# A change to a kernel

A Trainium2 kernel in raw Bass. Each change is traced through the code before it is run; then its result is given, and at the end why.

## The inputs

From the reference program:

~~~python
D_MODEL = 1024
BATCH = 1
SEQ = 256
DEPTH = 1
FOURIER_GROUPS = 4
FOURIER_GROUP_DIM = 128
D_FOURIER = FOURIER_GROUPS * FOURIER_GROUP_DIM
D_CONV = D_MODEL
CONV_WIDTH = 3
N_BRANCHES = 2
D_IN_PROJ = D_FOURIER + 3 * D_CONV + N_BRANCHES * D_MODEL
N_EXPERTS = 16
EC_CAPACITY = 2
D_EXPERT = 2048
N_MOD = 6
RMS_EPS = 1e-6
HEAD_DIM = 64
NSA_HEADS = 8
NSA_KV_GROUPS = 2
NSA_HPG = NSA_HEADS // NSA_KV_GROUPS
NSA_WIDTH = NSA_HEADS * HEAD_DIM
NSA_KV_WIDTH = NSA_KV_GROUPS * HEAD_DIM
CMP_LEN = 32
CMP_STRIDE = 16
CMP_HIDDEN = 2 * HEAD_DIM
SLC_BLOCK = 64
SLC_TOPN = 16
WINDOW = 512
MOBA_HEADS = 8
MOBA_WIDTH = MOBA_HEADS * HEAD_DIM
MOBA_BLOCK = 256
MOBA_TOPK = 3
TOTAL_HEADS = NSA_HEADS + MOBA_HEADS
Q_CHUNK = 32
COL_WIDTHS = (NSA_WIDTH, 6 * NSA_KV_WIDTH, 3 * NSA_HEADS, NSA_WIDTH, 3 * MOBA_WIDTH, MOBA_WIDTH, 2 * D_MODEL)
IN_COLS = NSA_WIDTH + 6 * NSA_KV_WIDTH + 3 * NSA_HEADS + NSA_WIDTH + 3 * MOBA_WIDTH + MOBA_WIDTH + 2 * D_MODEL
DEPTH_3 = 2
def setup_inputs(seed=0):
    out = dict(first_inputs(seed))
    for name, value in second_inputs(seed + 1).items():
        if name != "x":
            out[name + "_2"] = value
    for name, value in third_inputs(seed + 2).items():
        if name != "x":
            out[name + "_3"] = value
    return out
def setup_inputs(seed=0):
    import zlib
    import numpy as np
    out = dict(_drawn_inputs(seed))
    spreads = {}
    factors = {'g_norm_mix': 3.807,
     'b_gate': 8.0,
     'g_norm_moe': 5.534,
     'b_router': 8.0,
     'cmp_pe_k_2': 8.0,
     'na_rpb_3': 6.211,
     'diff_lambda_3': 6.296,
     'diff_subln_3': 2.78,
     'mla_q_norm_3': 8.0,
     'mla_kv_norm_3': 8.0}
    for name, (base, spread) in spreads.items():
        noise = np.random.default_rng([zlib.crc32(name.encode()), seed]).standard_normal(out[name].shape)
        drawn = base * np.exp(spread * noise) if base else spread * noise
        out[name] = __import__('jax').numpy.asarray(drawn.astype(out[name].dtype))
    for name, factor in factors.items():
        out[name] = (out[name] * factor).astype(out[name].dtype)
    return out
~~~

## The kernel

This version passes the check below. Parts that the changes do not touch are left out, as marked.

~~~python
import math
from contextlib import ExitStack
import numpy as np
import concourse.bass as bass
from concourse import mybir
ALU = mybir.AluOpType
ACT = mybir.ActivationFunctionType
AX_X = mybir.AxisListType.X
F32 = mybir.dt.float32
F32R = mybir.dt.float32r
P = 128
T = 256
TT = T // P
D = 1024
KT = D // P
# ... lines 16 to 23 left out
NHEAD = 16
HD = 64
NCMP = (T - 32) // 16 + 1
# ... lines 27 to 33 stand in the diff
NA_SPAN = T // GRID_W
REL = 2 * T
NAREL = 2 * GRID_W
# ... lines 37 to 43 left out
def build_constants():
# ... lines 45 to 67 left out
    mult = sum(((np.abs(rel) <= w // 2) & (rel % d == 0)).astype(np.int64) for w, d in NDIL)
    add = np.zeros((P, REL))
# ... lines 70 to 83 left out
    return kept, at, dft, np.concatenate([tri, slots], axis=1).astype(np.float32), \
        np.concatenate([hot, add], axis=1).astype(np.float32)
def slope(i):
# ... lines 87 to 94 stand in the diff
          + names("qb", 2) + names("kb", 2) + names("vb", 2) + names("zb", 2)
          + names("mA", 4) + names("mB", 4) + names("yt", 4)
          + ["wa0", "wa1", "wb0", "wb1", "wa2", "wa3", "wb2", "wb3"] + names("wo2_", 4))
AT = {n: i for i, n in enumerate(PIECES)}
LP = (names("n4_", 4) + ["qa0", "ka0", "va0", "qb0", "kb0", "vb0", "vc0", "cq", "ckv", "kr", "qc0", "kc0", "cqT", "ckvT"]
      + names("uq", 2) + names("ukv", 2) + names("qm", 2) + names("km", 2) + names("mix", 4) + names("wo3_", 4)
      + names("n5_", 4) + names("gu", 22) + names("down", 4))
assert len(AT) == len(PIECES)
# ... lines 103 to 109 stand in the diff
UAT = {n: i for i, n in enumerate(UNITS)}
U2AT = {n: i for i, n in enumerate(UNITS2)}
L3 = names("win", 6) + names("wo", 2) + names("gu", 11) + names("dn", 6)
L3AT = {n: i for i, n in enumerate(L3)}
# ... lines 114 to 123 left out
for _i, _n in enumerate(_rest):
# ... lines 125 to 134 left out
LAST = {UAT[f"ada{i}"]: AT[f"ada{i}"] for i in range(12)}
LAST[UAT["win0"]] = AT["uf1"]
for _i in range(10):
    LAST[UAT[f"win{_i + 1}"]] = AT[("v", "b", "c", "ga", "gb")[_i // 2] + str(2 * (_i % 2) + 1)]
for _n in ("wf", "wc", "wo"):
    for _i in range(2):
        LAST[UAT[f"{_n}{_i}"]] = AT[f"{_n}{2 * _i + 1}"]
LAST2 = ({U2AT[u]: AT[p] for u, p in (("qa", "qa1"), ("kv", "vs"), ("kvwg", "vcn"), ("w1", "hk"), ("za", "za1"),
                                         ("qb", "qb1"), ("kb", "kb1"), ("vb", "vb1"), ("zb", "zb1"),
                                         ("mg0", "mA1"), ("mg1", "mA3"), ("mg2", "mB1"), ("mg3", "mB3"),
                                         ("ab0", "wb1"), ("ab1", "wb3"), ("wo2_0", "wo2_1"), ("wo2_1", "wo2_3"))})
CH1 = [(f"uf{h}", UAT["win0"], KT, 512, 256 * h, 256, 0, f"uf{h}") for h in range(2)]
for _b, _n in enumerate(("v", "b", "c", "ga", "gb")):
    CH1 += [(f"{_n}{h}", UAT["win1"] + 2 * _b + h // 2, KT, 512, 256 * (h % 2), 256, 0, f"{_n}{h}") for h in range(4)]
for _n, _k in (("wf", 4), ("wc", KT), ("wo", KT)):
    CH1 += [(f"{_n}{h}", UAT[f"{_n}{h // 2}"], _k, 512, 256 * (h % 2), 256, 0, f"{_n}{h}") for h in range(4)]
CH2 = [(f"qa{h}", U2AT["qa"], KT, 512, 256 * h, 256, 0, f"qa{h}") for h in range(2)]
CH2 += [("kc", U2AT["kv"], KT, 512, 0, 256, 0, "kc"), ("ksvs", U2AT["kv"], KT, 512, 256, 256, 0, "vs"),
        ("kwvw", U2AT["kvwg"], KT, 280, 0, 256, 0, "vw"), ("gnsa", U2AT["kvwg"], KT, 280, 256, 24, 0, "gnsa")]
CH2 += [(f"{n}{h}", U2AT[n], KT, 512, 256 * h, 256, 0, f"{n}{h}") for n in ("za", "qb", "kb", "vb", "zb") for h in range(2)]
# ... lines 155 to 159 left out
CH3 = [(n, i // 2, KT, 512, 256 * (i % 2), 256, 0, n)
       for i, n in enumerate(("qa0", "ka0", "va0", "qb0", "kb0", "vb0", "vc0", "cq"))]
# ... lines 162 to 175 left out
for _i, _n in enumerate(_tail):
# ... lines 177 to 191 left out
def program(nc, a, cst_at, out):
    with ExitStack() as ctx:
        def sb(name, cols, parts=P):
            return ctx.enter_context(nc.sbuf_tensor(name, [parts, cols], F32))[:, :]
        def sem(name):
            return ctx.enter_context(nc.semaphore(name))
        def dram(name, shape):
            return nc.dram_tensor(name, shape, F32, kind="Internal").ap()
        def twice(name, cols):
            with nc.sbuf_tensor(name, [P, cols], F32) as t:
                t = t[:, :]
            return t, ctx.enter_context(nc.sbuf_tensor(name + "_r", [P, cols], F32R))[:, :]
        ring, ring_r = twice("ring", RINGM * SLOT)
# ... lines 205 to 207 left out
        vec1 = sb("vec1", 112)
# ... lines 209 to 212 left out
        psum = ctx.enter_context(nc.psum_tensor("psum", [P, 8, 512], F32))[:, :, :]
# ... lines 214 to 218 left out
        ident, ones = K("ident"), K("ones")
        class Place:
            def __init__(self, at):
                self.at = at
            def __call__(self, n):
                self.at += n
                assert self.at <= ARENA, self.at
                return arena[:, self.at - n:self.at]
        pl = Place(0)
        gate_m, gate_f, gbc = pl(D), pl(D), pl(D)
        tri = pl(TT * T).rearrange("p (k t) -> p k t", k=TT)
# ... lines 230 to 236 stand in the diff
        b_at = pl.at
        bT = pl(KT * T).rearrange("p (k t) -> p k t", k=KT)
        convH, convL = R(v_at, KT, 1)[:, 0], R(b_at, KT, 1)[:, 0]
        ga_at = pl.at
        gaT = pl(KT * T).rearrange("p (k t) -> p k t", k=KT)
        gbT = pl(KT * T).rearrange("p (k t) -> p k t", k=KT)
        Bcs = gbT.rearrange("p (g h) t -> p g (h t)", g=4)
        fmR = R(pl.at, 4)
        pl(2 * 4 * T)
        dfts = pl(TT * 2 * T).rearrange("p (k n) -> p k n", k=TT)
        dftg = pl(2 * P).rearrange("p (c n) -> p c n", c=2)
        vrow = pl(2 * P).rearrange("p (c n) -> p c n", c=2)
# ... lines 249 to 257 stand in the diff
        xn1 = vT.rearrange("p k t -> p (k t)").rearrange("p (t d) -> p t d", t=TT)
        mtmp = uf.rearrange("p t n -> p (t n)")
# ... lines 260 to 318 left out
        v3 = p3(3 * TT * T).rearrange("p (c t n) -> p c t n", c=3, t=TT)
# ... lines 320 to 346 left out
        mod = small(48)
        Am, Bm, Af = small(8), small(8), small(8)
# ... lines 349 to 355 left out
        subg = small(LAYERS * HD).rearrange("p (l n) -> p l n", l=LAYERS)
# ... lines 357 to 373 left out
        g_free = [sem(f"g_free{i}") for i in range(4)]
        in_x, in_cst, in_vec, in_b1 = sem("in_x"), sem("in_cst"), sem("in_vec"), sem("in_b1")
# ... lines 376 to 381 left out
        mod_mm = sem("mod_mm")
# ... lines 383 to 399 left out
        in_t5, in_na, in_fin, in_lam = sem("in_t5"), sem("in_na"), sem("in_fin"), sem("in_lam")
        in_rel, rel_st, rel_rep, rel_na = sem("in_rel"), sem("rel_st"), sem("rel_rep"), sem("rel_na")
# ... lines 402 to 413 left out
        def chunk(blk, c):
            _, n, kt, width, c0, cols, at, _ = (CH1, CH2, CH3)[blk][c]
# ... lines 416 to 429 left out
        def piece(eng, i, l=None):
            if l is None:
                eng.wait_ge(g_ready, i + 1)
            else:
                eng.wait_ge(g3_ready, l * LPN + (i + 1))
        def bank_free(eng, i, l=None):
            if i >= 4:
                if l is None:
                    eng.wait_ge(g_free[i % 4], i // 4)
                else:
                    eng.wait_ge(g3_free[i % 4], l * (LPN // 4) + i // 4)
        def taken(eng, *idx, l=None):
            for i in sorted({i % 4: i for i in sorted(idx)}.values()):
                if l is None:
                    eng.wait_ge(g_free[i % 4], i // 4 + 1)
                else:
                    eng.wait_ge(g3_free[i % 4], l * (LPN // 4) + (i // 4 + 1))
        def G(i):
            return psum[:, i % 4, :]
# ... lines 449 to 470 left out
        class High(Splitter):
            def split(self, c, i):
# ... lines 473 to 485 left out
                nc.scalar.copy(high[:, k, :], w[:, k, :]).then_inc(c_high[blk], 1)
# ... lines 487 to 527 left out
            return dict(q=qaT[part_, h // 2, qs], k=kk[part_, g, 0:nk], widths=[P] * (t + 1), dist=dist,
                        slope=slope(2 * h), v=[vv[:, u, g * HD:g * HD + HD] for u in range(t + 1)],
                        out=out_, coef=gn[:, t, 8 * i + h:8 * i + h + 1], first=False)
# ... lines 531 to 557 stand in the diff
                for dst, src in moves:
                    sp.dma_start(dst, src).then_inc(w_ready[n % RING], 16)
            def cols(w, c0, n, kt=KT):
# ... lines 561 to 569 stand in the diff
                    sp.dma_start(dfts, a["c_dft"][:, 0:TT * 2 * T].rearrange("p (k n) -> p k n", k=TT)).then_inc(in_b1, 16)
# ... lines 571 to 579 stand in the diff
            for nm, w in (("wc", "w_conv_out"), ("wo", "w_o")):
                for i in range(2):
                    n = UAT[f"{nm}{i}"]
                    unit(n, (dst(n, KT, 512), cols(a[w], 512 * i, 512)))
# ... lines 584 to 586 left out
            def expert_unit(e, i):
# ... lines 588 to 594 left out
                sp.dma_start(d, src).then_inc(wm_ready[i % RINGM], 16)
            for i in [(N_MOE + j) % RING for j in range(RING)] + [RING]:
                prev = max(n for n in range(N_MOE) if n % RING == i) if i < RING else N_MOE - 1
                sp.wait_ge(g_ready, LAST[prev] + 1)
                expert_unit(0, i)
            with sp.Fori(0, NE - 1) as e:
                for i in range(RINGM, UPE):
                    sp.wait_ge(e_unit, e * UPE + (i - RINGM + 1))
                    expert_unit(e, i)
                for i in range(RINGM):
                    sp.wait_ge(e_unit, e * UPE + (i + RINGM + 1))
                    expert_unit(e + 1, i)
            for i in range(RINGM, UPE):
                sp.wait_ge(e_unit, (NE - 1) * UPE + (i - RINGM + 1))
                expert_unit(NE - 1, i)
            def unit2(name, *moves):
                n = U2AT[name]
                if n < RING:
                    sp.wait_ge(e_unit, (NE - 1) * UPE + RINGM + n + 1)
                else:
                    sp.wait_ge(g_ready, LAST2[n - RING] + 1)
                for d, src in moves:
                    sp.dma_start(d, src).then_inc(w2_ready[n % RING], 16)
# ... lines 618 to 639 left out
            for l in range(LAYERS):
                def unit3(name, *moves):
                    n = L3AT[name]
                    if n < RING and l == 0:
                        prev = max(m for m in LAST2 if m % RING == n)
                        sp.wait_ge(g_ready, LAST2[prev] + 1)
                    else:
                        m, ll = (n - RING, l) if n >= RING else (n + len(L3) - RING, l - 1)
                        if m in LAST3:
                            sp.wait_ge(g3_ready, ll * LPN + LAST3[m] + 1)
                        else:
                            sp.wait_ge(w3_dn, ll * 10 + 2 * (m - L3AT["dn0"]) + 2)
                    for d, src in moves:
                        sp.dma_start(d, src).then_inc(w3_ready[n % RING], 16)
# ... lines 654 to 663 left out
                if l == 0:
                    sp.wait_ge(x4_done, 1)
                    sp.wait_ge(rel_rep, 16)
                    for h in range(8):
                        for t in range(TT):
                            o = T - 1 - t * P
                            src = t5_rep[h, o:o + P * (REL - 1)].rearrange("(q w) -> q w", w=REL - 1)[:, 0:T]
                            sp.dma_start(t5b[:, h, t, :], src).then_inc(in_t5, 16)
# ... lines 672 to 682 left out
            sp.wait_ge(y_out, 2)
            sp.dma_start(out.rearrange("b (t p) d -> p (b t) d", p=P), x).then_inc(s_out, 16)
            sp.wait_ge(s_out, 16)
        @block.gpsimd
        def _(pool):
            nc.gpsimd.memset(neghalf, -0.5).then_inc(consts_set, 1)
            nc.gpsimd.memset(csil.rearrange("p k n -> p (k n)"), 0.0).then_inc(consts_set, 1)
# ... lines 690 to 692 left out
            def rstd_of(k):
                pool.wait_ge(n_sq, 2 * k + 2)
                nc.gpsimd.tensor_scalar(rstd, ssq, 1.0 / D, EPS, ALU.mult, ALU.add).then_inc(n_ms, 1)
# ... lines 696 to 713 left out
            pool.dma_start(t5_rep[:, 0:P * REL].rearrange("r (q n) -> r q n", q=P),
                           t5_row.unsqueeze(1).broadcast_to([8, P, REL])).then_inc(rel_rep, 16)
# ... lines 716 to 718 left out
            pool.dma_start(brow, a["b_router"].partition_broadcast(P).squeeze(1)).then_inc(in_route, 16)
# ... lines 720 to 723 left out
            pool.dma_start(gbc, a["norm_post_2"].partition_broadcast(P).squeeze(1)).then_inc(in_post, 16)
# ... lines 725 to 753 left out
            pool.dma_start(gbc, a["final_norm_3"].unsqueeze(0).partition_broadcast(P).squeeze(1)).then_inc(in_fin, 16)
            roots(rstd, ssq, [(0, 2, D)], n3_sq, n3_ms, LAYERS * 4 + 2, LAYERS * 2 + 1).then_inc(n3_rstd, 1)
        @block.scalar
        def _(act):
            def squares(xn, src=x, sq=n_sq, done=None):
                for t in range(TT):
                    if done is not None:
# ... lines 761 to 766 stand in the diff
            act.wait_ge(in_x, 16)
# ... lines 768 to 779 stand in the diff
                high.ahead(C1AT[f"uf{i - AT['uf0']}"])
                piece(act, i)
                h = i - AT["uf0"]
                nc.scalar.copy(uf[:, :, 256 * h:256 * h + 256],
                               G(i).rearrange("p (t n) -> p t n", t=TT)).then_inc(g_free[i % 4], 1)
            for g in range(4):
                i = AT[f"dfta{g}"]
                piece(act, i)
                nc.scalar.copy(Bcs[:, g, :], G(i)).then_inc(g_free[i % 4], 1)
            for nm, dstT in (("v", vT), ("b", bT)):
                for h in range(4):
                    i = AT[f"{nm}{h}"]
                    high.ahead(C1AT[f"{nm}{h}"])
# ... lines 793 to 800 stand in the diff
                    high.ahead(C1AT[f"{nm}{h}"])
                    piece(act, i)
                    for m in range(2):
                        k = 2 * h + m
# ... lines 805 to 810 stand in the diff
            act.wait_ge(x1_done, 4)
            act.wait_ge(n_rstd, 1)
# ... lines 813 to 818 left out
            for h in range(4):
                i = AT[f"h2n{h}"]
                piece(act, i)
                nc.scalar.copy(h2n[:, h // 2, 512 * (h % 2):512 * (h % 2) + 512], G(i)).then_inc(g_free[i % 4], 1)
            with act.Fori(0, NE) as e:
                act.wait_ge(e_unit, e * UPE + 4)
                nc.scalar.activation(sil, psum[:, 0, :], ACT.Silu).then_inc(e_sil, 1)
                act.wait_ge(e_hTp, e + 1)
                nc.scalar.copy(hT.rearrange("p s n -> p (s n)"), psum[:, 3, :]).then_inc(e_hT, 1)
                act.wait_ge(e_unit, e * UPE + UPE)
                nc.scalar.copy(ysb, psum[:, 2, 0:T]).then_inc(e_y, 1)
# ... lines 830 to 867 left out
            def probs_of(j, J, turned, used, probs, base=0, pbuf=pbuf):
# ... lines 869 to 874 left out
                nc.scalar.copy(d, psum[0:w[0], 6, 0:len(w) * P]).then_inc(probs, 1)
# ... lines 876 to 976 left out
        def _(pe):
            def mm(o, l, r, s=True, e=True):
                return nc.tensor.matmul(o, l, r, start=s, stop=e)
            def unit(n):
                pe.wait_ge(w_ready[n % RING], landed(n))
            def ready(o, l):
                return o.then_inc(g_ready if l is None else g3_ready, 1)
# ... lines 984 to 990 left out
            def split_ready(blk, name, l):
                c = (C1AT, C2AT, C3AT)[blk][name]
                pe.wait_ge(c_low[blk], (0 if l is None else l * (2 * len(CH3))) + 2 * (c + 1))
# ... lines 994 to 1036 left out
            pe.wait_ge(in_vec, 16 * 13)
            pe.wait_ge(in_cst, 16)
            nc.tensor.transpose(psum[:, 5, 0:112], vrow[0:112, 0, :], ident[0:112, 0:112])
            nc.tensor.transpose(psum[:, 5, 128:206], vrow[0:78, 1, :], ident[0:78, 0:78]).then_inc(v_used, 1)
            pe.wait_ge(in_rel, 48)
            mm(psum[0:8, 7, :], t5tab[0:32, :], t5hot[0:32, :]).then_inc(v_used, 1)
            pe.wait_ge(rel_src, 1)
            pe.wait_ge(c_act, 1)
            def mod_second(u):
# ... lines 1046 to 1059 stand in the diff
                w = slot(n).rearrange("p (k c) -> p k c", k=KT)
                for k in range(2):
# ... lines 1062 to 1070 stand in the diff
            pe.wait_ge(n_xn, 1)
            turn_x(AT["n1_0"], xn1)
            for h in range(2):
                rows3(AT[f"uf{h}"], 0, f"uf{h}", xs, first=AT["n1_0"] if h == 0 else None)
            taken(pe, AT["uf0"], AT["uf1"])
            pe.wait_ge(in_b1, 16 * 4)
            for g in range(4):
                i = AT[f"dfta{g}"]
                bank_free(pe, i)
                for k in range(TT):
                    o = mm(G(i), uf[:, k, g * P:g * P + P], dfts[:, k, :], k == 0, k == 1)
                o.then_inc(g_ready, 1)
            for h in range(2):
                i = AT[f"dftb{h}"]
                bank_free(pe, i)
                for m in range(2):
                    g = 2 * h + m
                    taken(pe, AT[f"dfta{g}"])
# ... lines 1089 to 1097 stand in the diff
            pe.wait_ge(conv_done, 4)
            for h in range(4):
                cols3(AT[f"wc{h}"], 0, f"wc{h}", (convH, convL))
            for h in range(4):
                rows3(AT[f"wo{h}"], 0, f"wo{h}", xs, counted=z_done if h == 0 else None)
# ... lines 1103 to 1206 left out
            mm(G(i)[:, 0:2 * NCMP], w[:, 0:P], hk[:, 0, 0:2 * NCMP]).then_inc(g_ready, 1)
# ... lines 1208 to 1212 left out
            def scores(j, J, s_, m_, base=0):
                if j >= 2:
                    pe.wait_ge(m_, base + (j - 1))
                mm(psum[:, 4 + j % 2, 0:sum(J["widths"])], J["q"], J["k"]).then_inc(s_, 1)
# ... lines 1217 to 1226 left out
            def values(j, J, p_, d_, o_, base=0, pbuf=pbuf):
                pe.wait_ge(p_, base + (j + 1))
                if j >= 1:
                    pe.wait_ge(d_, base + j)
                n = len(J["widths"])
                for i, w in enumerate(J["widths"]):
                    o = mm(psum[:, 7, 0:HD], pbuf[0:w, j % 2, i * P:i * P + P], J["v"][i], i == 0, i == n - 1)
                o.then_inc(o_, 1)
# ... lines 1235 to 1270 left out
            with pe.Fori(0, LAYERS) as l:
# ... lines 1272 to 1277 left out
                win = ("qa0", "ka0", "va0", "qb0", "kb0", "vb0", "qc0", "kc0", "vc0", "cq")
# ... lines 1279 to 1361 left out
        def _(dve):
# ... lines 1363 to 1370 left out
            def modulated(first, A, B, l=None, whole=None):
                for h in range(4):
# ... lines 1373 to 1385 left out
                    o.then_inc((g_free if l is None else g3_free)[i % 4], 1)
# ... lines 1387 to 1395 left out
            v.tensor_copy(vec2, psum[:, 5, 128:206]).then_inc(v_cols, 1)
            dve.wait_ge(v_used, 2)
            dve.wait_ge(in_rel, 48)
            v.scalar_tensor_tensor(t5vec[0:8, :], psum[0:8, 7, :], -1.0, diladd[0:8, :], ALU.mult,
                                   ALU.add).then_inc(rel_src, 1)
            dve.wait_ge(in_lam, 32)
            lr = lamraw.rearrange("p l (a b n) -> p l a b n", a=2, b=2)
            for l in range(LAYERS):
                v.tensor_tensor(lamprod[:, l, :, :], lr[:, l, :, 0, :], lr[:, l, :, 1, :], ALU.mult)
                v.tensor_scalar(subg[:, l, :], subg[:, l, :], 1.0 - LAM_INIT[l], None, ALU.mult)
            v.drain()
            v.tensor_reduce(lamsum, lamprod.rearrange("p l c n -> p (l c) n"), AX_X, ALU.add).then_inc(lam_s, 1)
# ... lines 1408 to 1410 left out
            for l in range(LAYERS):
                v.tensor_tensor(lamneg[:, l:l + 1], lamexp[:, 2 * l + 1:2 * l + 2], lamexp[:, 2 * l:2 * l + 1], ALU.subtract)
# ... lines 1413 to 1429 stand in the diff
                low.half(0, i)
            modulated(AT["n1_0"], Am, mod[:, 0:8])
            low.ahead(-1)
            for h in range(2):
                low.ahead(C1AT[f"uf{h}"])
            for h in range(2):
                i = AT[f"dftb{h}"]
                piece(dve, i)
                parts(pair(G(i)), (fmR[:, 0], fmR[:, 1]), slice(2 * h, 2 * h + 2)).then_inc(g_free[i % 4], 1)
# ... lines 1439 to 1444 stand in the diff
                piece(dve, i)
                if h == 0:
# ... lines 1447 to 1449 left out
                v.tensor_tensor(cv[:, 2 * h:2 * h + 2, 1:T + 1], pair(G(i)), vT[:, 2 * h:2 * h + 2, :],
                                ALU.mult).then_inc(g_free[i % 4], 1)
                v.drain()
                w = [vec1[:, 72 + 8 * j + 2 * h:74 + 8 * j + 2 * h] for j in range(3)]
                for m in range(2):
                    v.tensor_scalar(mtmp[:, m * T:m * T + T], cv[:, 2 * h + m, 0:T], w[0][:, m:m + 1], None, ALU.mult)
                for j in (1, 2):
                    v.drain()
                    for m in range(2):
                        v.scalar_tensor_tensor(mtmp[:, m * T:m * T + T], cv[:, 2 * h + m, j:T + j], w[j][:, m:m + 1],
                                               mtmp[:, m * T:m * T + T], ALU.mult, ALU.add)
# ... lines 1461 to 1463 left out
                v.drain()
                parts(temp(h), (convH, convL), slice(2 * h, 2 * h + 2)).then_inc(conv_done, 1)
# ... lines 1466 to 1471 stand in the diff
                    piece(dve, i)
                    if h == 0:
                        for j in range(4):
                            taken(dve, AT[("ga" if nm == "wf" else "gb") + str(j)])
                    g = gate[:, 2 * h:2 * h + 2, :]
                    v.tensor_tensor(g, pair(G(i)), g, ALU.mult).then_inc(g_free[i % 4], 1)
                    if nm == "wc":
# ... lines 1479 to 1484 left out
            for h in range(4):
# ... lines 1486 to 1490 left out
                v.tensor_tensor(mt, G(i).rearrange("p (t n) -> p t n", t=TT),
                                gate_m[:, c].unsqueeze(1).broadcast_to([P, TT, 256]), ALU.mult).then_inc(g_free[i % 4], 1)
                v.drain()
                v.tensor_tensor(x[:, :, c], x[:, :, c], mt, ALU.add).then_inc(x1_done, 1)
# ... lines 1495 to 1500 left out
            v.tensor_tensor(lg, G(i)[:, 0:TT * NE].rearrange("p (t e) -> p t e", t=TT),
                            brow.unsqueeze(1).broadcast_to([P, TT, NE]), ALU.add).then_inc(g_free[i % 4], 1)
# ... lines 1503 to 1512 left out
            v.tensor_copy(work[0:NE, :], G(i)[0:NE, 0:T]).then_inc(g_free[i % 4], 1)
# ... lines 1514 to 1522 left out
            v.tensor_copy(maskn, G(i)[:, 0:TT * NE].rearrange("p (t e) -> p t e", t=TT)).then_inc(g_free[i % 4], 1)
# ... lines 1524 to 1526 left out
            v.scalar_tensor_tensor(posm, maskn, -1000.0, G(i)[:, 0:TT * NE].rearrange("p (t e) -> p t e", t=TT),
                                   ALU.mult, ALU.add).then_inc(g_free[i % 4], 1)
# ... lines 1529 to 1542 left out
            with dve.Fori(0, NE) as e:
# ... lines 1544 to 1548 left out
                v.tensor_copy(xeT.rearrange("p k c -> p (k c)"), psum[:, 3, 0:KT * CAP]).then_inc(e_xe, 1)
                dve.wait_ge(e_selTp, e + 1)
                v.tensor_copy(selT, psum[:, 2, 0:T]).then_inc(e_selT, 1)
                dve.wait_ge(e_sil, e + 1)
                dve.wait_ge(e_unit, e * UPE + 8)
                v.tensor_tensor(gu, sil, psum[:, 1, :], ALU.mult).then_inc(e_gu, 1)
# ... lines 1555 to 1560 left out
            for t in range(TT):
                v.tensor_tensor(acc[:, t, :], acc[:, t, :], gate_f, ALU.mult)
                v.drain()
                v.tensor_tensor(x[:, t, :], x[:, t, :], acc[:, t, :], ALU.add).then_inc(x2_done, 1)
# ... lines 1565 to 1576 left out
            def doubled(name, d):
# ... lines 1578 to 1582 left out
                o.then_inc(g_free[i % 4], 1)
# ... lines 1584 to 1589 left out
            o.then_inc(g_free[i % 4], 1)
# ... lines 1591 to 1610 left out
            def least(j, J, s_, t_, m_, base=0, sbuf=sbuf):
# ... lines 1612 to 1624 left out
                else:
                    v.memset(spare[:, j:j + 1], 0.0)
                    v.tensor_tensor_reduce(sbuf[:, b, 0:nk], scored, J["bias"], 1.0, 3e38,
                                           ALU.add, ALU.min, jmin[:, b:b + 1]).then_inc(m_, 1)
            def finish(j, J, x_, o_, d_, base=0):
# ... lines 1630 to 1637 left out
                if J["first"]:
                    v.tensor_scalar(J["out"], psum[:, 7, 0:HD], jrec[:, b:b + 1], None, ALU.mult).then_inc(d_, 1)
                else:
                    v.scalar_tensor_tensor(J["out"], psum[:, 7, 0:HD], jrec[:, b:b + 1], J["out"],
                                           ALU.mult, ALU.add).then_inc(d_, 1)
# ... lines 1643 to 1658 left out
            for h in range(4):
                i = AT[f"yt{h}"]
                piece(dve, i)
                parts(pair(G(i)), (yR[:, 0], yR[:, 1]), slice(2 * h, 2 * h + 2)).then_inc(g_free[i % 4], 1)
            low.ahead(C2AT["mB3"])
            for q in range(2):
                for nm, gate in (("wa", mAT), ("wb", mBT)):
                    for h in (2 * q, 2 * q + 1):
                        i = AT[f"{nm}{h}"]
                        piece(dve, i)
                        if h == 0:
                            dve.wait_ge(merge_done, 1 if nm == "wa" else 2)
                        g = gate[:, 2 * h:2 * h + 2, :]
                        v.tensor_tensor(g, pair(G(i)), g, ALU.mult).then_inc(g_free[i % 4], 1)
# ... lines 1673 to 1686 left out
            v.tensor_tensor(x, x, mixn, ALU.add).then_inc(x4_done, 1)
# ... lines 1688 to 1694 left out
            def head_squares():
# ... lines 1696 to 1698 left out
                v.tensor_reduce(hstat[:, 0:8], hsq.rearrange("p t h n -> p (t h) n"), AX_X, ALU.add).then_inc(d_sq, 1)
# ... lines 1700 to 1708 left out
            with dve.Fori(0, LAYERS) as l:
# ... lines 1710 to 1726 left out
                for kind, n in PLAN3:
# ... lines 1728 to 1759 left out
                    elif n == "uq1":
# ... lines 1761 to 1768 left out
                        v.tensor_tensor(x2, rp[:, 2, :, :, :], rp[:, 3, :, :, :], ALU.add).then_inc(rope_q, 1)
                    elif n == "ukv1":
# ... lines 1771 to 1777 left out
                        v.tensor_tensor(kcat[:, :, :, 80:96], wide[2], wide[3], ALU.add).then_inc(rope_k, 1)
# ... lines 1779 to 1785 left out
                for h in range(4):
# ... lines 1787 to 1789 left out
                    v.tensor_tensor(x[:, :, c], G(i).rearrange("p (t n) -> p t n", t=TT), x[:, :, c],
                                    ALU.add).then_inc(g3_free[i % 4], 1)
# ... lines 1792 to 1808 left out
                for q in range(4):
# ... lines 1810 to 1812 left out
                    v.tensor_tensor(xs, G(i), xs, ALU.add).then_inc(g3_free[i % 4], 1)
# ... lines 1814 to 1819 left out
INPUTS = ["x", "c", "w_ada", "b_ada", "g_norm_mix", "w_in", "b_gate", "w_fourier", "w_conv", "w_conv_out", "w_o",
          "g_norm_moe", "w_router", "b_router", "w_gate_e", "w_up_e", "w_down_e", "g_final", "norm_pre_2", "w_in_2",
          "cmp_pe_k_2", "cmp_w1_k_2", "cmp_w2_k_2", "cmp_pe_v_2", "cmp_w1_v_2", "cmp_w2_v_2", "w_branch_a_2",
          "w_branch_b_2", "w_o_2", "norm_post_2", "attn_norm_3", "w_in_3", "na_rpb_3", "diff_lambda_3",
          "diff_subln_3", "mla_q_norm_3", "w_uq_3", "mla_kv_norm_3", "w_ukv_3", "t5_table_3", "w_o_3", "ffn_norm_3",
          "w_gate_3", "w_up_3", "w_down_3", "final_norm_3"]
# ... lines 1826 to 1832 stand in the diff
    handles = {n: nc.dram_tensor("in_" + n, v.shape, mybir.dt.from_np(v.dtype), kind="ExternalInput").ap()
               for n, v in arrays.items()}
# ... lines 1835 to 1838 left out
~~~

## The check

Each version is built for the chip and then run in the instruction-level simulator with its race detector on. The run must end, and the outputs must be finite and agree with the reference within bounds. A version can fail by a data race, a semaphore race, a deadlock, NaN or inf, wrong values, a read of memory that it has not written, or a refusal by the build. The simulator fills memory that was never written with NaN and refuses most reads of bytes that still belong to an earlier tile. The race detector takes semaphore waits and drains, with what follows from them, as order. Queue order serves between TensorE's matmuls and transposes, except in the row-tile case below; on another engine it does not order a compute instruction's write after an earlier compute instruction's read, whatever the distance. It also counts as data races, when nothing orders them, two engines on one PSUM bank and 32-partition quadrant, reads included; two matmuls from different row tiles of one tiling mode into one bank and quadrant; and two Pool instructions in which different Q7 cores both read or both write the same 16 partitions, the cores being counted from each operand's start partition. A wait on an engine's compute instruction covers its earlier compute instructions. Most reads of SBUF or PSUM bytes last written under another tensor's name are refused, padding included.

## Change 1, to the kernel above

~~~diff
--- before.py
+++ after.py
@@ -27,7 +27,7 @@
 DFF = ((8 * D + 3 * 256 - 1) // (3 * 256)) * 256
 FT = DFF // P
 LAYERS = 2
-ARENA = 19728
+ARENA = 21800
 GATE_UNITS = (4, 5, 10, 11)
 NDIL = ((128, 1), (512, 4), (2048, 16))
 GRID_W, NA_ROWS, NA_COLS = 64, 8, 16
@@ -87,8 +87,19 @@
     return float(np.float32(2.0 ** (-8.0 * (i + 1) / NHEAD)))
 def names(prefix, n):
     return [f"{prefix}{i}" for i in range(n)]
-PIECES = (names("ada", 12) + names("n1_", 4) + names("uf", 2) + names("dfta", 4) + names("dftb", 2)
-          + names("v", 4) + names("b", 4) + names("c", 4) + names("ga", 4) + names("gb", 4)
+ADA_FIRST = (2, 3, 0, 1)
+ADA_AFTER = {"v1": 4, "v3": 5, "b1": 8, "b3": 9, "c1": 6, "c3": 7, "ga1": 10, "ga3": 11}
+ADA_ORDER = ADA_FIRST + tuple(ADA_AFTER.values())
+ADA_AT = {u: i for i, u in enumerate(ADA_ORDER)}
+def with_ada(pieces):
+    out = []
+    for n in pieces:
+        out.append(n)
+        if n in ADA_AFTER:
+            out.append(f"ada{ADA_AFTER[n]}")
+    return out
+PIECES = ([f"ada{u}" for u in ADA_FIRST] + names("n1_", 4) + names("uf", 2) + names("dfta", 4) + names("dftb", 2)
+          + with_ada(names("v", 4) + names("b", 4) + names("c", 4) + names("ga", 4) + names("gb", 4))
           + names("wf", 4) + names("wc", 4) + names("wo", 4) + names("n2_", 4)
           + ["rt"] + names("h2n", 4) + ["pt", "mk", "pos"]
           + names("n3_", 4) + names("qa", 2) + ["kc", "ks", "vs", "kw", "vw", "gnsa", "za0", "hk", "za1", "kcT", "vcn"]
@@ -103,7 +114,13 @@
 LAT = {n: i for i, n in enumerate(LP)}
 LPN = len(LP)
 assert LPN % 4 == 0
-UNITS = (names("ada", 12) + names("win", 11) + names("wf", 2) + names("wc", 2) + names("wo", 2))
+UNITS = [f"ada{u}" for u in ADA_FIRST] + ["win0"]
+for _i in range(1, 11):
+    UNITS.append(f"win{_i}")
+    _n = ("v", "b", "c", "ga", "gb")[(_i - 1) // 2] + str(2 * ((_i - 1) % 2) + 1)
+    if _n in ADA_AFTER:
+        UNITS.append(f"ada{ADA_AFTER[_n]}")
+UNITS += names("wf", 2) + names("wc", 2) + names("wo", 2)
 N_MOE = len(UNITS)
 UPE = 12
 UNITS2 = ["qa", "kv", "kvwg", "w1", "za", "qb", "kb", "vb", "zb"] + names("mg", 4) + names("ab", 2) + names("wo2_", 2)
@@ -230,7 +247,6 @@
         slot_id = pl(NE * CAP).rearrange("p (e c) -> p e c", e=NE)
         base1 = pl.at
         uf = pl(TT * 512).rearrange("p (t n) -> p t n", t=TT)
-        part = uf
         v_at = pl.at
         vT = pl(KT * T).rearrange("p (k t) -> p k t", k=KT)
         cv = pl(KT * (T + 2)).rearrange("p (k t) -> p k t", k=KT)
@@ -249,9 +265,10 @@
         t5tab = pl(8)
         t5vec = pl(REL)
         narow = pl(NAREL)
+        part = pl(2 * 512).rearrange("p (t n) -> p t n", t=2)
+        csil = pl(KT * 32).rearrange("p (k n) -> p k n", k=KT)
         early = Place(ga_at)
         t5hot, diladd = early(REL), early(REL)
-        csil = early(KT * 32).rearrange("p (k n) -> p k n", k=KT)
         lamraw = early(LAYERS * P).rearrange("p (l n) -> p l n", l=LAYERS)
         lamprod = early(LAYERS * 2 * 32).rearrange("p (l c n) -> p l c n", l=LAYERS, c=2)
         assert early.at <= ga_at + KT * T
@@ -531,27 +548,7 @@
         block = ctx.enter_context(nc.Block())
         @block.sync
         def _(sp):
-            sp.dma_start(vrow[0:48, 0, :], a["b_ada"].rearrange("l (r n) -> (l r) n", n=P)).then_inc(in_vec, 16)
-            for r0, n, t in ((48, 8, a["g_norm_mix"]), (56, 8, a["g_norm_moe"]), (64, 8, a["c"]),
-                             (88, 8, None), (96, 16, a["b_gate"])):
-                if t is not None:
-                    sp.dma_start(vrow[r0:r0 + n, 0, :], t.rearrange("l (r n) -> (l r) n", n=P)).then_inc(in_vec, 16)
-            sp.dma_start(vrow[72:96, 0, :], a["w_conv"].rearrange("l w (r n) -> (l w r) n", n=P)).then_inc(in_vec, 16)
-            r0 = 0
-            for t in ("norm_pre_2", "attn_norm_3", "ffn_norm_3", "mla_q_norm_3", "mla_kv_norm_3"):
-                v = a[t].rearrange("l (r n) -> (l r) n", n=P)
-                sp.dma_start(vrow[r0:r0 + v.shape[0], 1, :], v).then_inc(in_vec, 16)
-                r0 += v.shape[0]
-            for t in ("cmp_pe_k_2", "cmp_pe_v_2"):
-                sp.dma_start(vrow[r0:r0 + 16, 1, :], a[t].rearrange("l (r c) d -> (l r) (c d)", c=2)).then_inc(in_vec, 16)
-                r0 += 16
-            sp.dma_start(t5tab[0:32, :], a["t5_table_3"]).then_inc(in_rel, 16)
-            sp.dma_start(t5hot[0:32, :], a["c_rel"][0:32, 0:REL]).then_inc(in_rel, 16)
-            sp.dma_start(diladd[0:8, :], a["c_rel"][0:8, REL:2 * REL]).then_inc(in_rel, 16)
-            sp.dma_start(lamraw, a["diff_lambda_3"].rearrange("l c n -> l (c n)").partition_broadcast(P)).then_inc(in_lam, 16)
-            sp.dma_start(subg, a["diff_subln_3"].partition_broadcast(P)).then_inc(in_lam, 16)
             sp.dma_start(cst, a["c_kept"]).then_inc(in_cst, 16)
-            sp.dma_start(x, a["x"].rearrange("b (t p) d -> p (b t) d", p=P)).then_inc(in_x, 16)
             def unit(n, *moves):
                 if n >= RING:
                     sp.wait_ge(g_ready, LAST[n - RING] + 1)
@@ -561,9 +558,18 @@
                 return w.rearrange("l (k p) n -> p (l k) n", p=P)[:, 0:kt, c0:c0 + n]
             def dst(n, kt, c, at=0):
                 return slot(n)[:, at:at + kt * c].rearrange("p (k c) -> p k c", k=kt)
-            for i in range(12):
-                n = UAT[f"ada{i}"]
-                unit(n, (dst(n, KT, 512), cols(a["w_ada"], 512 * i, 512)))
+            def ada(u):
+                n = UAT[f"ada{u}"]
+                unit(n, (dst(n, KT, 512), cols(a["w_ada"], 512 * u, 512)))
+            def win(i):
+                n = UAT[f"win{i}"]
+                unit(n, (dst(n, KT, 512), cols(a["w_in"], 512 * i, 512)))
+            for u in ADA_FIRST:
+                ada(u)
+                if u == ADA_FIRST[1]:
+                    sp.dma_start(x, a["x"].rearrange("b (t p) d -> p (b t) d", p=P)).then_inc(in_x, 16)
+            for i in range(11):
+                win(i)
                 if i == 0:
                     sp.dma_start(gate_m, a["b_ada"][:, 2 * D:3 * D].partition_broadcast(P).squeeze(1)).then_inc(in_b1, 16)
                     sp.dma_start(gate_f, a["b_ada"][:, 5 * D:6 * D].partition_broadcast(P).squeeze(1)).then_inc(in_b1, 16)
@@ -571,9 +577,8 @@
                     sp.dma_start(dftg, a["c_dft"][:, TT * 2 * T:].rearrange("p (k n) -> p k n", k=2)).then_inc(in_b1, 16)
                     sp.dma_start(arena[:, 3 * D:3 * D + 1024], a["c_moe"]).then_inc(in_moe, 16)
                     sp.dma_start(gbc, a["g_final"].unsqueeze(0).partition_broadcast(P).squeeze(1)).then_inc(in_moe, 16)
-            for i in range(11):
-                n = UAT[f"win{i}"]
-                unit(n, (dst(n, KT, 512), cols(a["w_in"], 512 * i, 512)))
+                if UNITS[UAT[f"win{i}"] + 1][:3] == "ada":
+                    ada(int(UNITS[UAT[f"win{i}"] + 1][3:]))
             for i in range(2):
                 n = UAT[f"wf{i}"]
                 unit(n, (dst(n, 4, 512), cols(a["w_fourier"], 512 * i, 512, 4)))
@@ -761,6 +766,31 @@
                         act.wait_ge(done, t + 1)
                     nc.scalar.activation(xn[:, t, :], src[:, t, :], ACT.Square,
                                          accum_out=ssq[:, t:t + 1]).then_inc(sq, 1)
+            act.dma_start(vrow[0:48, 0, :], a["b_ada"].rearrange("l (r n) -> (l r) n", n=P)).then_inc(in_vec, 16)
+            for r0, n, t in ((48, 8, a["g_norm_mix"]), (56, 8, a["g_norm_moe"]), (64, 8, a["c"]),
+                             (88, 8, None), (96, 16, a["b_gate"])):
+                if t is not None:
+                    act.dma_start(vrow[r0:r0 + n, 0, :], t.rearrange("l (r n) -> (l r) n", n=P)).then_inc(in_vec, 16)
+            act.dma_start(vrow[72:96, 0, :], a["w_conv"].rearrange("l w (r n) -> (l w r) n", n=P)).then_inc(in_vec, 16)
+            r0 = 0
+            for t in ("norm_pre_2", "attn_norm_3", "ffn_norm_3", "mla_q_norm_3", "mla_kv_norm_3"):
+                v = a[t].rearrange("l (r n) -> (l r) n", n=P)
+                act.dma_start(vrow[r0:r0 + v.shape[0], 1, :], v).then_inc(in_vec, 16)
+                r0 += v.shape[0]
+            for t in ("cmp_pe_k_2", "cmp_pe_v_2"):
+                act.dma_start(vrow[r0:r0 + 16, 1, :], a[t].rearrange("l (r c) d -> (l r) (c d)", c=2)).then_inc(in_vec, 16)
+                r0 += 16
+            act.dma_start(t5tab[0:32, :], a["t5_table_3"]).then_inc(in_rel, 16)
+            act.dma_start(t5hot[0:32, :], a["c_rel"][0:32, 0:REL]).then_inc(in_rel, 16)
+            act.dma_start(diladd[0:8, :], a["c_rel"][0:8, REL:2 * REL]).then_inc(in_rel, 16)
+            act.dma_start(lamraw, a["diff_lambda_3"].rearrange("l c n -> l (c n)").partition_broadcast(P)).then_inc(in_lam, 16)
+            act.dma_start(subg, a["diff_subln_3"].partition_broadcast(P)).then_inc(in_lam, 16)
+            def ada_part(u):
+                i, p = AT[f"ada{u}"], ADA_AT[u]
+                piece(act, i)
+                if p >= 2:
+                    act.wait_ge(mod_mm, p - 1)
+                nc.scalar.copy(part[:, p % 2, :], G(i)).then_inc(g_free[i % 4], 1)
             act.wait_ge(v_cols, 1)
             act.wait_ge(consts_set, 2)
             nc.scalar.activation(csil[:, :, 0:1], vec1[:, 64:72].unsqueeze(2), ACT.Silu).then_inc(c_act, 1)
@@ -768,12 +798,8 @@
             squares(xn1)
             act.wait_ge(lam_s, 1)
             nc.scalar.activation(lamexp, lamsum, ACT.Exp).then_inc(lam_e, 1)
-            for u in range(12):
-                i = AT[f"ada{u}"]
-                piece(act, i)
-                if u >= 2:
-                    act.wait_ge(mod_mm, u - 1)
-                nc.scalar.copy(part[:, u % 2, :], G(i)).then_inc(g_free[i % 4], 1)
+            for u in ADA_FIRST:
+                ada_part(u)
             high = High(act, 0)
             high.ahead(-1)
             for i in (AT["uf0"], AT["uf1"]):
@@ -793,8 +819,12 @@
                     piece(act, i)
                     nc.scalar.copy(dstT[:, 2 * h:2 * h + 2, :],
                                    G(i).rearrange("p (k t) -> p k t", k=2)).then_inc(g_free[i % 4], 1)
+                    if f"{nm}{h}" in ADA_AFTER:
+                        ada_part(ADA_AFTER[f"{nm}{h}"])
             for h in range(4):
                 high.ahead(C1AT[f"c{h}"])
+                if f"c{h}" in ADA_AFTER:
+                    ada_part(ADA_AFTER[f"c{h}"])
             for b, (nm, dstT) in enumerate((("ga", gaT), ("gb", gbT))):
                 for h in range(4):
                     i = AT[f"{nm}{h}"]
@@ -805,6 +835,8 @@
                         o = nc.scalar.activation(dstT[:, k, :], G(i)[:, m * T:m * T + T], ACT.Sigmoid,
                                                  bias=vec1[:, 96 + 8 * b + k:97 + 8 * b + k])
                     o.then_inc(g_free[i % 4], 1)
+                    if f"{nm}{h}" in ADA_AFTER:
+                        ada_part(ADA_AFTER[f"{nm}{h}"])
             for nm in ("wf", "wc", "wo"):
                 for h in range(4):
                     high.ahead(C1AT[f"{nm}{h}"])
@@ -1046,14 +1078,14 @@
                 taken(pe, AT[f"ada{u}"])
                 if u not in GATE_UNITS:
                     for s in range(4):
-                        o = mm(psum[:, 4, 4 * u + s:4 * u + s + 1], part[:, u % 2, s * P:s * P + P], ones[:, 0:1])
+                        o = mm(psum[:, 4, 4 * u + s:4 * u + s + 1], part[:, ADA_AT[u] % 2, s * P:s * P + P], ones[:, 0:1])
                     o.then_inc(mod_mm, 1)
                 else:
                     r = GATE_UNITS.index(u)
                     if r >= 2:
                         pe.wait_ge(mod_done, r - 1)
-                    mm(psum[:, 6 + r % 2, :], ones, part[:, u % 2, :]).then_inc(mod_mm, 1)
-            for u in range(12):
+                    mm(psum[:, 6 + r % 2, :], ones, part[:, ADA_AT[u] % 2, :]).then_inc(mod_mm, 1)
+            def mod_first(u):
                 i, n = AT[f"ada{u}"], UAT[f"ada{u}"]
                 unit(n)
                 bank_free(pe, i)
@@ -1062,9 +1094,11 @@
                     for j in range(4):
                         o = mm(G(i)[32 * j:32 * j + 32, :], csil[:, 2 * j + k, :], w[:, 2 * j + k, :], k == 0, k == 1)
                 o.then_inc(g_ready, 1)
-                if u >= 1:
-                    mod_second(u - 1)
-            mod_second(11)
+            for p, u in enumerate(ADA_FIRST):
+                mod_first(u)
+                if p >= 1:
+                    mod_second(ADA_FIRST[p - 1])
+            mod_second(ADA_FIRST[-1])
             def W(n, kt, c, at=0):
                 return slot(n)[:, at:at + kt * c].rearrange("p (k c) -> p k c", k=kt)
             xs = (xR[:, 0], xR[:, 1])
@@ -1089,9 +1123,15 @@
                     for c in range(2):
                         o = mm(G(i)[:, m * T:m * T + T], dftg[:, c, :], Bcs[:, g, c * T:c * T + T], c == 0, c == 1)
                 o.then_inc(g_ready, 1)
-            for b, nm in enumerate(("v", "b", "c", "ga", "gb")):
+            prior = None
+            for nm in ("v", "b", "c", "ga", "gb"):
                 for h in range(4):
                     cols3(AT[f"{nm}{h}"], 0, f"{nm}{h}", xs)
+                    if f"{nm}{h}" in ADA_AFTER:
+                        mod_first(ADA_AFTER[f"{nm}{h}"])
+                    elif h % 2 == 0 and prior in ADA_AFTER:
+                        mod_second(ADA_AFTER[prior])
+                    prior = f"{nm}{h}"
             taken(pe, AT["dftb0"], AT["dftb1"])
             for h in range(4):
                 cols3(AT[f"wf{h}"], 0, f"wf{h}", (fmR[:, 0], fmR[:, 1]))
@@ -1413,17 +1453,14 @@
             v.drain()
             for l in range(LAYERS):
                 v.tensor_scalar(lamneg[:, l:l + 1], lamneg[:, l:l + 1], -LAM_INIT[l], None, ALU.add)
-            for r, u in enumerate(GATE_UNITS):
-                if u == 10:
-                    dve.wait_ge(mod_mm, 10)
-                    v.tensor_tensor(mod[:, 0:16], psum[:, 4, 0:16], vec1[:, 0:16], ALU.add)
-                    v.tensor_tensor(mod[:, 24:40], psum[:, 4, 24:40], vec1[:, 24:40], ALU.add)
-                    v.drain()
-                    v.scalar_tensor_tensor(Am, mod[:, 8:16], 1.0, vec1[:, 48:56], ALU.add, ALU.mult)
-                    v.scalar_tensor_tensor(Af, mod[:, 32:40], 1.0, vec1[:, 56:64], ALU.add, ALU.mult)
-                dve.wait_ge(mod_mm, u + 1)
+            def gate_half(r):
+                dve.wait_ge(mod_mm, ADA_AT[GATE_UNITS[r]] + 1)
                 g = (gate_m, gate_f)[r // 2][:, 512 * (r % 2):512 * (r % 2) + 512]
                 v.tensor_tensor(g, psum[:, 6 + r % 2, :], g, ALU.add).then_inc(mod_done, 1)
+            dve.wait_ge(mod_mm, 4)
+            v.tensor_tensor(mod[:, 0:16], psum[:, 4, 0:16], vec1[:, 0:16], ALU.add)
+            v.drain()
+            v.scalar_tensor_tensor(Am, mod[:, 8:16], 1.0, vec1[:, 48:56], ALU.add, ALU.mult)
             v.drain()
             low = Low(dve, 0)
             for i in range(2):
@@ -1439,6 +1476,8 @@
             for nm in "vb":
                 for h in range(4):
                     low.ahead(C1AT[f"{nm}{h}"])
+            gate_half(0)
+            gate_half(1)
             for h in range(4):
                 i = AT[f"c{h}"]
                 low.ahead(C1AT[f"c{h}"])
@@ -1466,6 +1505,13 @@
             for nm in ("ga", "gb"):
                 for h in range(4):
                     low.ahead(C1AT[f"{nm}{h}"])
+                    if f"{nm}{h}" == "gb1":
+                        gate_half(2)
+                        gate_half(3)
+                        dve.wait_ge(mod_mm, max(ADA_AT[u] for u in (6, 7, 8, 9)) + 1)
+                        v.tensor_tensor(mod[:, 24:40], psum[:, 4, 24:40], vec1[:, 24:40], ALU.add)
+                        v.drain()
+                        v.scalar_tensor_tensor(Af, mod[:, 32:40], 1.0, vec1[:, 56:64], ALU.add, ALU.mult)
             for nm, gate in (("wf", gaT), ("wc", gbT)):
                 for h in range(4):
                     i = AT[f"{nm}{h}"]
@@ -1826,7 +1872,7 @@
 def kernel(**inputs):
     import concourse.bacc as bacc
     from concourse.bass_utils import run_bass_kernel_spmd
-    nc = bacc.Bacc("TRN2", target_bir_lowering=False, num_devices=1)
+    nc = bacc.Bacc("TRN2", target_bir_lowering=False, num_devices=1, dynamic_dma_scratch_size=8192)
     kept, cst_at, dft, moe, rel = build_constants()
     arrays = {n: np.ascontiguousarray(inputs[n]) for n in INPUTS}
     arrays.update(c_kept=kept, c_dft=dft, c_moe=moe, c_rel=rel)
~~~

### Trace

1. Hunks in order.
 - ARENA goes from 19728 to 21800 columns.
 - PIECES interleaves ada pieces through `with_ada`; ADA_AT gives processing positions.
 - UNITS interleaves ada units between win units, so UAT changes.
 - `part` leaves uf; `part` and `csil` take new arena columns (1024 + 256), and `lamraw`/`lamprod` move within `early`.
 - SP loses the vrow, t5, lam and subg DMAs and issues `x` after the second ada; the in_b1/in_moe loads follow win0; ada units follow win units.
 - ACT issues the moved DMAs and gains `ada_part`, called for the first four and after the ADA_AFTER pieces.
 - PE splits `mod_first`/`mod_second` and interleaves them in v..gb.
 - DVE gets `gate_half`, an early Am, and Af at gb1.
 - The DMA scratch becomes 8192.

2. Space. 2072 columns × 4 = 8288 bytes of growth, against a scratch parameter of 8192. The full total cannot be formed because many `sb` calls are left out. The new places need 1280 columns, and 19728 + 1280 = 21008 is under 21800.

3. Counts after the move to ACT. in_vec: 1 + 4 + 1 + 5 + 2 = 13 DMAs, matching `pe.wait_ge(in_vec, 16 * 13)`. in_rel is 3 × 16 = 48 and in_lam is 2 × 16 = 32, both as waited. ACT issues them before its `v_cols` wait, so none of them sits behind its own consumer.

4. Piece indices. ada2, 3, 0, 1 = 0..3; n1 = 4..7; uf = 8, 9; dfta = 10..13; dftb = 14, 15; v0 16, v1 17, ada4 18, v2 19, v3 20, ada5 21, b0 22, b1 23, ada8 24, b2 25, b3 26, ada9 27, c0 28, c1 29, ada6 30, c2 31, c3 32, ada7 33, ga0 34, ga1 35, ada10 36, ga2 37, ga3 38, ada11 39, gb 40..43, wf0 44. PE follows this order: `cols3`, then `mod_first`. Each piece frees its bank once, so `i // 4` still counts correctly. `taken` keeps the largest index per bank, so non-contiguous groups such as 34, 35, 37, 38 are covered.

5. Could `part` be overwritten before PE reads it? `ada_part` at p waits `mod_mm` ≥ p - 1, which is the end of position p - 2, the same half. The order of `mod_second` is 2, 3, 0, 1, 4, 5, 8, 9, 6, 7, 10, 11: after v2 `prior` is "v1", giving 4; after b0 it gives 5; after gb0 it gives 11. This equals ADA_AT, so the counts match and the question closes.

6. Could banks 4, 6 and 7 collide? DVE reads bank 4 columns 0:16 after mod_mm 4. The next PE write there is u = 8, after the uf pieces. Those depend on the operand that DVE's later `modulated` produces, so DVE's read is earlier. Gate u = 10 writes bank 6 after `mod_done` ≥ 1, and u = 11 writes bank 7 after ≥ 2. The second bank 4 read follows `gate_half(3)`, which waits for mod_mm 12. Closed.

7. gate_m on DVE needs in_b1. The printed `gate_half` waits only on mod_mm; any DVE wait on in_b1 lies in left-out lines, in both versions. This stays open without a finding.

8. Unit indices: ada 0..3, win0 4, win1 5, ada4 6, win2 7, ada5 8, win3 9, ada8 10, win4 11, ada9 12, win5 13, ada6 14, win6 15, ada7 16, win7 17, ada10 18, win8 19, ada11 20, win9 21, win10 22, wf 23, 24. There are 29 in total, as before. LAST is keyed by name, so `LAST[UAT["win2"]]` becomes LAST[7] = piece v3 = 20, and LAST[6] = ada4 = 18. SP loads in this order, so its side is consistent.

9. Does every other consumer find units by name? `CH1 += [(f"{_n}{h}", UAT["win1"] + 2 * _b + h // 2, KT, 512, 256 * (h % 2), ...` is unchanged by the diff. It assumes that win1..win10 are contiguous. By hand:
 - v0, v1: 5 + 0 + 0 = 5 = win1, correct.
 - v2, v3: 5 + 0 + 1 = 6 = ada4; win2 at 7 was meant.
 - b0, b1: 7 = win2; win3 was meant.
 - c0, c1: 9 = win3; win5 at 13 was meant.
 - gb2, gb3: 5 + 8 + 1 = 14 = ada6; win10 at 22 was meant.
 So every mixing chunk after v1 names the wrong unit.

10. What follows on the machine? `chunk` unpacks n from CH1, and the split in High does `nc.scalar.copy(high[:, k, :], w[:, k, :])`, reading the ring. PE therefore multiplies xs by w_ada columns for v2, v3 and by misplaced w_in columns afterwards. Finite wrong values are certain if the run reaches comparison.

11. Is the ring read still protected against reload? SP refills the slot of unit m when `g_ready` reaches LAST[m] + 1. For unit 6 that is piece 18, ada4, which PE finishes before the `cols3` of v2. ada4 does not depend on the splits of v2 or v3, so neither ACT's reads nor DVE's low reads of slot 6 for them are ordered before the DMA of unit 6 + RING. Likewise unit 7 is released at piece 20 (v3), while b0 and b1 (22, 23) are split from it; unit 14 is released at piece 30, while gb2 is piece 42. The printed waits of the split side concern arrival, and `landed(n)` for an old unit is already met, so nothing holds the reader behind the refill or the refill behind the reader. The Trainium skill's page on DMA engines says that the order an author has is the completion semaphore; here the refill waits on a piece that no longer follows the read.

12. Could this hang instead? The split waits ask for older units than before, so they are met earlier, and SP waits on pieces that PE still produces in order. No cycle appears. A semaphore race is not evident either: the refill of a slot waits on a PE piece that itself waited for the unit's landing.

13. Forecast: the stale contiguous unit formula in CH1 makes ACT and DVE read ring slots whose reload nothing printed orders against them. The race detector should meet that before any output comparison. Wrong values are the certain second consequence, should no race be reported.

Verdict before the run: it fails with a data race (chance of passing: 3 in 100).

### Result

The version failed with a data race.

~~~text
RaceCondition: Single-core race (core 0)
READ(ring) without proper synchronization with prior op WRITE(ring_r) which is DVE instruction #45, but this READ is only synchronized with DVE instructions through #42.
Prior Instruction I-9622 : DVE TensorTensor wait:S[c_high0]>=9 out=[dt.float32r@ring_r_set+4096:[[24576, 128], [512, 4], [1, 256]]] in=[dt.float32@ring_set+4096:[[24576, 128], [512, 4], [1, 256]], dt.float32@ring_r_set+20480:[[24576, 128], [1, 1024]]] op=AluOpType.subtract  update:S[c_low0]++1
Current Instruction I-2443 :  PE Matmult wait:S[g_free2]>=4 out=[dt.float32@psum_set+1024:[[4096, 32], [1, 512]]] in=[dt.float32@ring_set+4096:[[24576, 128], [1, 512]], dt.float32@arena_set+20632:[[21800, 128], [1, 32]]] start_tensor_calc=True stop_tensor_calc=False tile_size=(128, 32) tile_position=(0, 0) 
~~~

## Trying a fix

Step 9 found this fault: chunk v2 names unit 6, `ada4`, not `win2`. The DVE subtract (`c_high0` ≥ 9, first half of chunk 4) rewrites columns from 4096, which the PE `Matmult` with `csil` (20632) reads raw. Each chunk must find its win unit by name.

~~~diff
--- before.py
+++ after.py
@@ -163,5 +163,5 @@
 CH1 = [(f"uf{h}", UAT["win0"], KT, 512, 256 * h, 256, 0, f"uf{h}") for h in range(2)]
 for _b, _n in enumerate(("v", "b", "c", "ga", "gb")):
-    CH1 += [(f"{_n}{h}", UAT["win1"] + 2 * _b + h // 2, KT, 512, 256 * (h % 2), 256, 0, f"{_n}{h}") for h in range(4)]
+    CH1 += [(f"{_n}{h}", UAT[f"win{1 + 2 * _b + h // 2}"], KT, 512, 256 * (h % 2), 256, 0, f"{_n}{h}") for h in range(4)]
 for _n, _k in (("wf", 4), ("wc", KT), ("wo", KT)):
     CH1 += [(f"{_n}{h}", UAT[f"{_n}{h // 2}"], _k, 512, 256 * (h % 2), 256, 0, f"{_n}{h}") for h in range(4)]
~~~

By name, v2 and v3 take unit 7, b0 and b1 unit 9, and gb2 and gb3 unit 22, so no split touches an ada unit, and `LAST` again follows every reader. Counts and space stay as they are. Splits now wait for later units, but each such load waits on pieces already reachable. The left-out depth of `ahead` and the waits behind `gate_half` are the remaining risk, which looks moderate. Chance of passing: 84 in 100.

The patched version passed the check.

The pass confirms the lookup by name and shows that `ahead` and the waits behind `gate_half`, the risks the forecast took from left-out lines, do no harm in the simulator; the patched version was not run on a chip. It cures the fault, adds no order beyond what the right units need, and gives up no part of the change. The other printed tables already look up their interleaved units by name.

## Why change 1 failed

The rule, from the check, is that a write by one engine and a read by another of the same ring bytes need a semaphore order, and here DVE's split of v2 works in place on weights that PE still has to read unsplit. `twice` lays `ring_r` over `ring`, so the split changes the very bytes. Before the change the win units were neighbours in UNITS, so the same formula gave each chunk its own unit, and no split came near an ada unit. A chip would be harmed: the architecture page of the Trainium skill says that engines synchronise only through semaphores, and v2 would multiply the wrong columns whatever the timing (not run).

The trace in hindsight. The forecast was right, and step 9 found the real line, but the race was put on the wrong pair. Step 11 says "neither ACT's reads nor DVE's low reads" and step 13 "whose reload nothing printed orders": the reported pair is DVE's in-place write of slot 1 against PE's ada4 read, with no DMA in it. The refill race is likely too, but no run showed it. Step 11's "The printed waits of the split side concern arrival" is unsupported, since no wait of the split classes is printed, and its "slot 6" is unit 6, which lies in slot 1. Step 12's "a PE piece that itself waited for the unit's landing" is false for most win units: unit 7 is released by piece v3, whose chunk names unit 6, so v3 does not make PE wait for unit 7 to land. Step 10's "misplaced w_in columns afterwards" is false for half of those chunks: b2 and b3 get unit 8, ada5; c2 and c3 unit 10, ada8; ga2 and ga3 unit 12, ada9; gb2 and gb3 unit 14, ada6. The wrong values named second come from the same line, and the patched version does not have them. Its pass settles step 7's in_b1 doubt for the check.

To carry over. When units are interleaved into an index list, search the unchanged tables for arithmetic on a base index, and ask what in-place writes the misdirected users make, not only what they read.
